# A change to a kernel

A Trainium2 kernel in raw Bass. Each change is traced through the code before it is run; then its result is given, and at the end why.

## The inputs

From the reference program:

~~~python
D_MODEL = 1024
BATCH = 1
SEQ = 1024
DEPTH = 1
D_MIX = D_MODEL
RET_HEADS = 8
RET_HEAD_DIM = 64
RET_WIDTH = RET_HEADS * RET_HEAD_DIM
RET_CHUNK = 128
ROPE_BASE = 10000.0
DSA_HEADS = 8
DSA_HEAD_DIM = 64
DSA_WIDTH = DSA_HEADS * DSA_HEAD_DIM
DSA_LATENT = 128
IDX_HEADS = 8
IDX_DIM = 64
IDX_TOPK_MAX = 256
Q_BLOCK = 128
PLE_DIM = 256
D_FF = -(-8 * D_MODEL // (3 * 256)) * 256
EPS = 1e-6
IN_COLS = 4 * RET_WIDTH + DSA_WIDTH + DSA_LATENT + IDX_HEADS * IDX_DIM + IDX_DIM + IDX_HEADS
kernel_name = "hymba_style_retention_dsa_hybrid"
_drawn_inputs = setup_inputs
def setup_inputs(seed: int = 0) -> dict:
    key = jax.random.key(seed)
    ks = jax.random.split(key, 24)
    f32 = jnp.float32
    def nrm(k, shape, fan_in):
        return jax.random.normal(k, shape, f32) * (fan_in ** -0.5)
    def gain(k, shape):
        return 1.0 + 0.02 * jax.random.normal(k, shape, f32)
    def bias(k, shape):
        return 0.02 * jax.random.normal(k, shape, f32)
    L = DEPTH
    x = jax.random.normal(ks[0], (BATCH, SEQ, D_MODEL), f32)
    p = jax.random.normal(ks[1], (DEPTH, BATCH, SEQ, PLE_DIM), f32)
    offsets = jax.random.randint(ks[2], (BATCH, 1), 0, 1024, dtype=jnp.int32)
    positions = offsets + jnp.arange(SEQ, dtype=jnp.int32)[None, :]
    return {
        "x": x,
        "p": p,
        "positions": positions,
        "pre_mix_g": gain(ks[3], (L, D_MODEL)),
        "w_in": nrm(ks[4], (L, D_MODEL, IN_COLS), D_MODEL),
        "ret_norm_g": gain(ks[5], (L, RET_HEADS, RET_HEAD_DIM)),
        "ret_norm_b": bias(ks[6], (L, RET_HEADS, RET_HEAD_DIM)),
        "kv_norm_g": gain(ks[7], (L, DSA_LATENT)),
        "idx_k_norm_g": gain(ks[8], (L, IDX_DIM)),
        "idx_k_norm_b": bias(ks[9], (L, IDX_DIM)),
        "w_uk": nrm(ks[10], (L, DSA_HEADS, DSA_HEAD_DIM, DSA_LATENT), DSA_HEAD_DIM),
        "w_uv": nrm(ks[11], (L, DSA_HEADS, DSA_LATENT, DSA_HEAD_DIM), DSA_LATENT),
        "w_out": nrm(ks[12], (L, D_MIX, D_MODEL), D_MIX),
        "post_mix_g": gain(ks[13], (L, D_MODEL)),
        "pre_ffn_g": gain(ks[14], (L, D_MODEL)),
        "w_ffn_gate": nrm(ks[15], (L, D_MODEL, D_FF), D_MODEL),
        "w_ffn_up": nrm(ks[16], (L, D_MODEL, D_FF), D_MODEL),
        "w_ffn_down": nrm(ks[17], (L, D_FF, D_MODEL), D_FF),
        "post_ffn_g": gain(ks[18], (L, D_MODEL)),
        "w_ple_up": nrm(ks[19], (L, PLE_DIM, D_MODEL), PLE_DIM),
        "w_ple_gate": nrm(ks[20], (L, D_MODEL, D_MODEL), D_MODEL),
        "ple_norm_g": gain(ks[21], (L, D_MODEL)),
    }
def setup_inputs(seed=0):
    import zlib
    import numpy as np
    out = dict(_drawn_inputs(seed))
    spreads = {}
    factors = {'ret_norm_g': 20.082,
     'ret_norm_b': 19.814,
     'kv_norm_g': 5.943,
     'idx_k_norm_g': 3.347,
     'idx_k_norm_b': 3.91,
     'post_mix_g': 3.679,
     'pre_ffn_g': 3.819,
     'post_ffn_g': 19.524,
     'ple_norm_g': 23.85}
    for name, (base, spread) in spreads.items():
        noise = np.random.default_rng([zlib.crc32(name.encode()), seed]).standard_normal(out[name].shape)
        drawn = base * np.exp(spread * noise) if base else spread * noise
        out[name] = __import__('jax').numpy.asarray(drawn.astype(out[name].dtype))
    for name, factor in factors.items():
        out[name] = (out[name] * factor).astype(out[name].dtype)
    return out
~~~

## The kernel

This version passes the check below. Parts that the changes do not touch are left out, as marked.

~~~python
from contextlib import ExitStack
import numpy as np
import concourse.bass as bass
from concourse import mybir
F32 = mybir.dt.float32
F32R = mybir.dt.float32r
I32 = mybir.dt.int32
ALU = mybir.AluOpType
ACT = mybir.ActivationFunctionType
AX = mybir.AxisListType
P = 128
S = 1024
D = 1024
RT = S // P
KT = D // P
H = 8
HD = 64
NP = H // 2
# ... lines 19 to 24 left out
SMALL = P + HD + H
RW = 640
RV, RG_ = 2 * P, 4 * P
# ... lines 28 to 31 left out
ROUNDS = TOPK // 8
UNROLL = 8
TWO_PI = 2.0 * np.pi
MAGIC = 12582912.0
PI_CAP = 3.1415925
# ... lines 37 to 49 stand in the diff
    c2 = float(np.float32(np.round(c2 * 2.0 ** 20) / 2.0 ** 20))
# ... lines 51 to 57 stand in the diff
    kb = 1024
    def sb(name, shape, at, dt=F32):
# ... lines 60 to 67 stand in the diff
    IKB = sb("ikb", [P, HD], 2.5)
    INV = sb("inv", [P, 32], 2.75)
    COS = sb("cos", [P, RT, 32], 3)
    SIN = sb("sin", [P, RT, 32], 4)
    RT2 = sb("rt2", [P, 256], 5)
# ... lines 73 to 78 stand in the diff
    for name, n in (("ss0", 8), ("v0", 8), ("rs0", 8), ("half", 16), ("ssn", 16), ("vn", 16), ("rsn", 16),
                    ("mu", 8), ("pos", 8), ("sum", 16), ("rsum", 16), ("nmax", 4), ("ssm", 8), ("vm", 8),
                    ("rsm", 8), ("ssf", 8), ("vf", 8), ("rsf", 8)):
        cols[name] = SML[:, at:at + n]
        at += n
# ... lines 84 to 92 left out
    AQ = sb("aq", [P, NP, S], 148)
# ... lines 94 to 102 left out
    NXM = sb("nxm", [P, RT, HD], 184)
    KN = sb("kn", [P, RT, P], 186)
    KH = sb("kh", [P, S], 192.5, F32R)
    KL = sb("kl", [P, S], 196.5, F32R)
    AC = sb("ac", [P, RT, SMALL], 200.5)
# ... lines 108 to 117 stand in the diff
    Y = sb("y", [P, RT, P], 12)
    RG = sb("rg", [P, 512], 16)
    RB = sb("rb", [P, 512], 18)
    YRT = [sb(f"yrt{i}", [P, S], a) for i, a in enumerate((168, 192.5, 196.5, 200.5))]
    WO = sb("wo", [P, KT, D], 76)
# ... lines 123 to 133 left out
    YDT = sb("ydt", [P, NP, P], 134)
# ... lines 135 to 137 left out
    FTH = [sb(f"fth{i}", [P, KT, 512], a, F32R) for i, a in enumerate((148, 44))]
    FTL = sb("ftl", [P, KT, S], 12, F32R)
    WR0 = [sb(f"wrf{j}", [P, KT, P], a) for j, a in enumerate((72, 108))]
    RAWS = [sb(f"raws{i}", [P, 2, KT, P], a) for i, a in enumerate((60, 164))]
# ... lines 142 to 144 left out
    GH = [sb(f"gh{i}", [P, KT, P], a, F32R) for i, a in enumerate((68, 108))]
    GL = [sb(f"gl{i}", [P, KT, P], a, F32R) for i, a in enumerate((60, 164))]
    UH = [sb(f"uh{i}", [P, 4, P], a, F32R) for i, a in enumerate((72, 136))]
    UL = [sb(f"ul{i}", [P, 4, P], a, F32R) for i, a in enumerate((66, 170))]
# ... lines 149 to 158 left out
    HBP = [sb(f"hbp{i}", [P, 2, 512], a) for i, a in enumerate((136, 108))]
    HBX = sb("hbx", [P, 4, S], 12)
    HB = [[HBX[:, 2 * j:2 * j + 2, 512:S] for j in range(2)],
# ... lines 162 to 165 left out
    RWA = [sb(f"ra{i}", [P, 512], a[0]) for i, a in enumerate(RING)]
    RWB = [sb(f"rb{i}", [P, 512], a[1]) for i, a in enumerate(RING)]
    AL = [sb(f"al{i}", [P, 512], a[0], F32R) for i, a in enumerate(RING)]
    BL = [sb(f"bl{i}", [P, 512], a[1], F32R) for i, a in enumerate(RING)]
    AH = [sb(f"ah{i}", [P, 512], a[2], F32R) for i, a in enumerate(RING)]
    BH = [sb(f"bh{i}", [P, 512], a[3], F32R) for i, a in enumerate(RING)]
    FO = sb("fo", [P, 2, RT, 512], 12)
# ... lines 173 to 182 left out
    XS = [[sb(f"xs{i}{j}", [P, 512], a) for j, a in enumerate(b)] for i, b in enumerate(((164, 166), (10, 74)))]
    X2H = [sb(f"x2h{i}", [P, KT, P], a, F32R) for i, a in enumerate((180, 196))]
    X2L = [sb(f"x2l{i}", [P, KT, P], a, F32R) for i, a in enumerate((184, 200))]
# ... lines 186 to 189 left out
    JK2 = sb("jk2", [P, 512], 204)
    JF = sb("jf", [P, D], 6)
    SMF = sb("smf", [P, 64], 206.25)
    PS = ctx.enter_context(nc.psum_tensor("ps", [P, 8 * 512], F32))
    def bank(i, n=512):
# ... lines 195 to 201 stand in the diff
        v_out load_cd load_tab load_pos load_const load_gin load_gain load_wuk load_wo
        load_retg load_pn st_x1""".split()
    s = {n: sem(n) for n in names}
    load_x = [sem(f"load_x{i}") for i in range(RT)]
    load_raw = [sem(f"load_raw{i}") for i in range(8)]
# ... lines 207 to 217 left out
    def pair(j, n=1024):
        return PS[:, 1024 * j:1024 * j + n]
# ... lines 220 to 237 left out
    def rounds_beside(t):
        b, h = divmod(t, H)
        return ROUND_HEADS[:BESIDE.get(b, 0)].count(h)
    HALF = (slice(0, HD), slice(HD, P))
    def query_cols(g):
        return slice(0, 512 - B0 * P) if g < KT + 4 else slice(512 - B0 * P, S - B0 * P)
    KEYS_AT = KT + 5
# ... lines 245 to 251 stand in the diff
    YR_STEP = {1: NP - 2, 9: NP - 1}
    def at_block(t, lag):
        b, h = divmod(t - lag, H)
        return b if h == H - 1 and 0 <= b < RT else None
    def ret_pair_due(n):
        hp, r = divmod(n - YR_LAG, RT)
        return hp - 2 if r == 0 and 2 <= hp < NP else None
    def at_half(t, lag):
        g, h = divmod(t - lag, 4)
        return g if h == 3 and 0 <= g < 2 * RT else None
    def ql_due(t):
        b, h = divmod(t + 4, H)
# ... lines 264 to 280 left out
    tp_at = {u: n for n, u in enumerate(tp_use)}
# ... lines 282 to 285 left out
    ROWS_IN_TURN = (4, 5, 6, 7, 0, 1, 2, 3)
# ... lines 287 to 346 left out
    def _(sp):
# ... lines 348 to 350 left out
        def proj_weights(n):
            c, k = divmod(n, KT)
# ... lines 353 to 360 left out
            elif c == 0:
                sp.dma_start(dst[:, 0:P], w[:, C_AC:C_AC + P]).then_inc(sm, 16)
                sp.dma_start(dst[:, P:SMALL], w[:, C_IK:C_IK + HD + H]).then_inc(sm, 16)
            elif c == 6:
                sp.dma_start(dst[:, :], w[:, C_AQ:C_AQ + 512]).then_inc(sm, 16)
            else:
                src = w[:, 0:4 * 512].rearrange("p (g c) -> p g c", g=4)[:, :, (c - 2) * P:(c - 1) * P]
                sp.dma_start(dst[:, :].rearrange("p (g c) -> p g c", g=4), src).then_inc(sm, 16)
        def store_retention(n):
            hp, r = divmod(n, RT)
            sp.wait_ge(s["p_rot"], n + 1)
            sp.dma_start(ret_dram[hp, r * P:(r + 1) * P, :], STG[n % 2][:, :]).then_inc(st_ret[n % 2], 16)
# ... lines 373 to 378 stand in the diff
        for n in range(4, KT):
            proj_weights(n)
        for r in range(2, 5):
            sp.dma_start(XN[r][:, :], x_t[:, r, :]).then_inc(load_x[r], 16)
        with nc.allow_non_contiguous_dma(reason="1024 positions, once"):
            sp.dma_start(POSI[:, :], positions[0].rearrange("(r p) -> p r", p=P)).then_inc(s["load_pos"], 16)
        sp.dma_start(INV[:, :], inv_freq).then_inc(s["load_pos"], 16)
# ... lines 386 to 390 left out
        for g in range(-4, LAST):
            if g + 12 < LAST:
                proj_weights(g + 12)
            if 0 <= g - 17 < NP * RT:
                store_retention(g - 17)
        sp.wait_ge(s["t_unit"], 6 * RT)
        for hp in range(NP):
            for i in range(2):
# ... lines 399 to 405 stand in the diff
                    sp.wait_ge(s["a_silu"], hp - 1)
                    sp.wait_ge(s["t_ro"], RT * (hp - 2) + (half + 1) * RT // 2)
                sp.dma_start(RP[hp % 2][:, rows, :], ret_dram[hp].rearrange("(r p) c -> p r c", p=P)[:, rows, :])\
                  .then_inc(load_rp[hp % 2][half], 16)
# ... lines 410 to 414 left out
        sp.wait_ge(s["p_zero"], 6)
        for h in range(H):
            j = HD * (h % 2)
            sp.dma_start(WUK[j:j + HD, h, :], w_uk[0, h]).then_inc(s["load_wuk"], 16)
            sp.dma_start(WUV[:, h, j:j + HD], w_uv[0, h]).then_inc(s["load_wuk"], 16)
        sp.wait_ge(s["v_y"], NP)
# ... lines 421 to 424 left out
        def gate_up(g):
            for j, w in enumerate((w_ffn_gate, w_ffn_up)):
                src = w[0].rearrange("(k p) f -> p k f", p=P)[:, :, tile_of(g) * P:(tile_of(g) + 1) * P]
                sp.dma_start(RAWS[g % 2][:, j, :, :], src).then_inc(load_wr[g % 2], 16)
        for b in range(RT):
            if b == RT - 2:
                sp.wait_ge(s["t_lg"], (RT - 1) * H)
                for j, w in enumerate((w_ffn_gate, w_ffn_up)):
# ... lines 433 to 438 left out
            sp.dma_start(x1_dram[b * P:(b + 1) * P, :], XR[b % 2][:, :]).then_inc(s["st_x1"], 16)
# ... lines 440 to 459 left out
        def down(n):
# ... lines 461 to 475 left out
            src = h_dram[phi + i][:, half, :] if kind == "h" else hs_dram[phi, i][:, half, :]
            sp.dma_start(RWA[n % DRING][:, :], src).then_inc(load_dr[n % DRING], 16)
            kind, i, dh = DOWN_COLS[m]
            if kind == "w":
                src = w_ffn_down[0, (phi + i) * P:(phi + i + 1) * P, dh * 512:(dh + 1) * 512]
            else:
                src = wt_dram[phi, i]
            sp.dma_start(RWB[n % DRING][:, :], src).then_inc(load_dr[n % DRING], 16)
# ... lines 484 to 498 left out
        for n in range(DRING, DSTEPS):
            down(n)
            if n == 7:
                sp.dma_start(WUR[:, :, :], w_ple_up[0].rearrange("(k p) d -> p k d", p=P)).then_inc(load_wg[0], 16)
# ... lines 503 to 505 left out
            if n in GATE_STEP:
                k = GATE_STEP.index(n)
                sp.dma_start(WGR[:, k, 1, :], w_ple_gate[0, k * P:(k + 1) * P, :]).then_inc(load_wg[k % 2], 16)
# ... lines 509 to 524 left out
    def _(pe):
# ... lines 526 to 556 left out
        def unit(g):
# ... lines 558 to 566 left out
            for k in range(KT):
# ... lines 568 to 571 left out
                if c in (1, 6):
                    m, half = u % 4, u // 4
                    cs, rs = slice(m * P, (m + 1) * P), slice(half * 512 + 512 - unit_width(g), (half + 1) * 512)
                    last = mm3(o, hi[:, k, cs], lo[:, k, cs], XTH[:, k, rs], XTL[:, k, rs], k == 0, k == KT - 1)
                else:
                    rs = slice(u * P, (u + 1) * P)
                    last = mm3(o, XTH[:, k, rs], XTL[:, k, rs], hi[:, k, 0:width(c)], lo[:, k, 0:width(c)],
# ... lines 579 to 589 left out
        def pair_bank(n):
            hp, r = divmod(n, RT)
# ... lines 592 to 595 left out
            if n >= 2:
                pe.wait_ge(s["a_rb"], n - 1)
            if ret_pair_due(n - RAHEAD - 1) is not None:
                pe.wait_ge(s["a_yrt"], ret_pair_due(n - RAHEAD - 1) + 1)
            rp, o = RP[hp % 2], bank(n % 2)
# ... lines 601 to 608 stand in the diff
            pe.wait_ge(s["a_rb"], n + 1)
            if n >= 2:
                pe.wait_ge(s["a_st"], n - 1)
# ... lines 612 to 633 stand in the diff
            pe.wait_ge(s["v_y"], hp + 1)
            pe.wait_ge(s["a_rb"], min((hp + 2) * RT + YR_LAG + RAHEAD + 1, NP * RT))
            for r in range(RT):
                m = pe.transpose(pair(0)[:, r * P:(r + 1) * P], Y[:, r, :], ID)
# ... lines 638 to 650 stand in the diff
            if tp_at[use] >= 1:
                pe.wait_ge(s["a_tp"], tp_at[use])
        def ms_free(use):
            a, v = ms_read(ms_at[use])
            if a:
# ... lines 656 to 658 left out
        def latent_queries(b, half):
            ms_free(("ql", b, half))
            for hh in range(4):
                h = 4 * half + hh
                m = pe.matmul(bank(7)[:, hh * P:(hh + 1) * P], WUK[:, h, :], AQ[:, h // 2, b * P:(b + 1) * P],
                              start=True, stop=True)
            m.then_inc(s["t_ms"], 1)
        def logits(t):
            b, h = divmod(t, H)
# ... lines 668 to 674 left out
            for k0 in range(0, keys, 512):
                k1 = min(k0 + 512, keys)
                m = pe.matmul(pair(t % 2)[:, k0:k1], QL[b % 2][:, h, :], CKVT[:, k0:k1], start=True, stop=True)
# ... lines 678 to 706 left out
        def pair_outputs_transposes(hp):
            pe.wait_ge(s["v_y"], hp + 1)
# ... lines 709 to 712 left out
            if hp < NP - 1:
                pe.wait_ge(s["t_tp"], tp_at[("yr", hp)] + 1)
                pe.sem_inc(s["t_yr"], 1)
        def out_projection(b, part):
# ... lines 717 to 720 left out
            for k in range(part * NP, (part + 1) * NP):
                src = YRT[k][:, b * P:(b + 1) * P] if k < NP else YDT[:, k - NP, :]
# ... lines 723 to 733 left out
        pe.wait_ge(s["a_yrt"], NP - 2)
        pe.wait_ge(s["a_rb"], NP * RT)
# ... lines 736 to 740 left out
        pe.wait_ge(s["a_o"], NP * RT)
# ... lines 742 to 856 left out
        def down(n):
# ... lines 858 to 860 left out
            for r in (0, 2, 1, 3) if n == 0 else range(4):
                if phi == 0:
                    down_bank_free(m, r)
                rs = slice(r * P, (r + 1) * P)
# ... lines 865 to 868 left out
        def x2_transposes(i):
# ... lines 870 to 874 left out
            for k in range(KT):
                src = FO[:, k // 4, ROWS_IN_TURN[i], k % 4 * P:(k % 4 + 1) * P]
# ... lines 877 to 892 left out
        def embed(i):
# ... lines 894 to 900 left out
            rs = slice(r * P, (r + 1) * P)
# ... lines 902 to 916 left out
    def _(act):
        sc = nc.scalar
        def square(r):
# ... lines 920 to 922 left out
            sc.activation(pair(3), XN[r][:, :], ACT.Square, accum_out=cols["ss0"][:, r:r + 1]).then_inc(s["a_sq"], 1)
        def x_hi(r):
            act.wait_ge(s["t_xt"], r + 1)
            sc.copy(XTH[:, :, r * P:(r + 1) * P], pair(1 + r % 2).rearrange("p (k c) -> p k c", k=KT))\
              .then_inc(s["a_xh"], 1)
        def w_hi(n):
            c, k = divmod(n, KT)
# ... lines 930 to 933 left out
            sc.copy(WBH[c % 2][:, k, 0:w], RAW[raw_slot(n)][:, 0:w]).then_inc(s["a_whi"], 1)
        def evacuate(g):
            c, u = divmod(g, KT)
            act.wait_ge(s["t_unit"], g + 1)
            o = bank(g % 2)
            m, half = u % 4, u // 4
            if c == 1:
                for h, j in enumerate(HALF):
                    ins = sc.copy(QS[j, 2 * m + h, query_cols(g)], bank(g % 2, unit_width(g))[j, :])
            elif c == 6:
                ins = sc.copy(AQ[:, m, half * 512:(half + 1) * 512], o)
            elif c == 0:
                ins = sc.copy(AC[:, u, :], o[:, 0:SMALL])
            else:
# ... lines 948 to 957 stand in the diff
                ins = sc.copy(STG[n % 2][:, RG_:RG_ + P], o[:, 3 * P:4 * P])
            ins.then_inc(s["a_ev"], 1)
        for r in range(RT + 5):
            if r < RT:
# ... lines 962 to 974 left out
        for g in range(KT, 2 * KT):
            w_hi(g + KT)
            evacuate(g)
            if g == KEYS_AT:
                act.wait_ge(s["t_nt"], 1)
                sc.copy(KH[:, :], pair(1)).then_inc(s["a_kh"], 1)
        def relu_scores(n):
            o = pair(1 + n % 2, (B0 + n // H + 1) * P)
# ... lines 983 to 986 left out
                relu_scores(n)
            if g + KT < LAST:
                w_hi(g + KT)
            evacuate(g)
# ... lines 991 to 1005 stand in the diff
                act.wait_ge(s["v_y"], hp - 1)
            act.wait_ge(s["t_ro"], n + 1)
            sc.copy(O[hp % 2][:, r, :], bank(6 + n % 2, P)).then_inc(s["a_o"], 1)
        def ret_gate(hp):
            for half in range(2):
                act.wait_ge(load_rp[hp % 2][half], 16 * (hp // 2 + 1))
            if hp >= 2:
                act.wait_ge(s["v_y"], hp - 1)
            sc.activation(SGR[hp % 2][:, :, :], RP[hp % 2][:, :, RG_:RG_ + P], ACT.Silu).then_inc(s["a_silu"], 1)
        def read_ret(hp):
            if hp == 0:
                for i in range(2):
                    act.wait_ge(st_ret[i], 16 * 4 * NP)
            act.wait_ge(s["t_yr"], hp + 1)
# ... lines 1020 to 1032 stand in the diff
                read_ret(ret_pair_due(n))
        def read_queries(b, half):
            n = ms_at[("ql", b, half)]
            act.wait_ge(s["t_ms"], n + 1)
            if b >= 2:
                act.wait_ge(s["t_lg"], H * (b - 1))
            sc.mul(QL[b % 2][:, 4 * half:4 * half + 4, :], bank(7).rearrange("p (h c) -> p h c", h=4), HD ** -0.5)\
              .then_inc(s["a_ms"], 1)
        def exponent(t):
            b, h = divmod(t, H)
# ... lines 1043 to 1050 left out
        def read_probs(t):
# ... lines 1052 to 1055 left out
            sc.copy(PT[t % 2][:, 0:keys], pair(2, keys)).then_inc(s["a_tp"], 1)
        def read_latent(g):
# ... lines 1058 to 1060 left out
            sc.copy(OTS[g % 2][:, :], bank(6)).then_inc(s["a_ots"], 1)
        def read_y(b):
# ... lines 1063 to 1065 left out
            sc.copy(YDT[:, :, :], bank(7).rearrange("p (k c) -> p k c", k=NP)).then_inc(s["a_ms"], 1)
        def read_mix(b):
# ... lines 1068 to 1070 left out
            sc.copy(MXS[:, :], pair(2)).then_inc(s["a_tp"], 1)
# ... lines 1072 to 1081 left out
        def read_ffn_rows(b):
            act.wait_ge(s["t_tp"], tp_at[("ft", b)] + 1)
            sc.copy(FTR[:, :, b * P:(b + 1) * P], pair(2).rearrange("p (k c) -> p k c", k=KT)).then_inc(s["a_tp"], 1)
        def rows_hi(half, k):
            sc.copy(FTH[half][:, k, :], FTR[:, k, half * 512:(half + 1) * 512]).then_inc(s["a_fth"], 1)
        def second_gate_hi():
# ... lines 1088 to 1090 left out
            sc.copy(WH[1][:, :, :, :], RAWS[1][:, :, :, :]).then_inc(s["a_gh"], 1)
        def sum_rows_hi(i):
# ... lines 1093 to 1099 left out
            sc.copy(TH[i][:, :, :], TS[i][:, :, :]).then_inc(s["a_fth"], 1)
        def weights_hi(g, part):
            slot = g % 2
            if part == 0:
# ... lines 1104 to 1111 left out
                sc.copy(GH[slot][:, :, :], RAWS[slot][:, 0, :, :]).then_inc(s["a_gh"], 1)
            elif part == 1:
# ... lines 1114 to 1118 left out
                sc.copy(SSH[slot][:, :, :, :], SS[slot][:, :, :, :]).then_inc(s["a_gh"], 1)
            else:
# ... lines 1121 to 1127 left out
                sc.copy(UH[slot][:, :, :], RAWS[slot][:, 1, 4:KT, :]).then_inc(s["a_gh"], 1)
        def silu_gate(f, half):
# ... lines 1130 to 1133 left out
            sc.activation(SG[half][:, :], bank(4 * f + 2 * half), ACT.Silu).then_inc(s["a_sg"], 1)
        def first_term(g):
# ... lines 1136 to 1138 left out
            sc.copy(S1B[:, :], bank(g % 2)).then_inc(s["a_sg"], 1)
        def silu_first(g):
            act.wait_ge(s["t_gu"], gu_at(g, 2))
            act.wait_ge(s["v_ht"], ev_at[("h1", g - 1)] if g > G0 else 4)
            sc.activation(SG[0][:, :], bank(g % 2), ACT.Silu).then_inc(s["a_sg"], 1)
# ... lines 1144 to 1152 left out
        sc.copy(CKVT[:, :], pair(0)).then_inc(s["a_nt"], 1)
        read_queries(0, 0)
        read_queries(0, 1)
        for t in range(STEPS + TAIL):
# ... lines 1157 to 1170 left out
            if t in YR_STEP:
                act.wait_ge(s["t_tp"], tp_at[("yr", YR_STEP[t])] + 1)
                sc.copy(YRT[YR_STEP[t]][:, :], pair(2)).then_inc(s["a_tp"], 1)
# ... lines 1174 to 1204 left out
        def down_hi(n):
# ... lines 1206 to 1214 left out
            sc.copy(AH[i][:, :], RWA[i][:, :]).then_inc(s["a_dhh"], 1)
            sc.copy(BH[i][:, :], RWB[i][:, :]).then_inc(s["a_dhh"], 1)
        def store_hidden(g):
            phi, j = divmod(g, 2)
            act.wait_ge(s["v_ht"], ev_at[("hidden", g, 1) if g < 2 else ("h2", g)])
            src = HBP[j][:, :, :] if phi == 0 else HB[phi % 2][j]
            act.dma_start(h_dram[tile_of(g)], src).then_inc(st_h[phi % 2], 16)
# ... lines 1222 to 1252 left out
        def square_into(use, src, col):
# ... lines 1254 to 1256 left out
            sc.activation(junk[:, :], src, ACT.Square, accum_out=SMF[:, col:col + 1]).then_inc(s["a_sqs"], 1)
# ... lines 1258 to 1267 left out
        def read_product(m, r):
# ... lines 1269 to 1271 left out
            sc.copy(FO[:, 0, 4 + r if m == 1 else r, :], bank(r)).then_inc(s["a_fo"], 1)
        def x2_hi(i):
# ... lines 1274 to 1278 left out
            sc.copy(X2H[i % 2][:, :, :], pair(2 + i % 2).rearrange("p (k c) -> p k c", k=KT)).then_inc(s["a_x2h"], 1)
        for n in range(4, DSTEPS):
# ... lines 1281 to 1285 left out
            if n == 10:
                act.wait_ge(load_wg[0], 16)
                sc.copy(WUH[:, :, :], WUR[:, :, :]).then_inc(s["a_wgh"], 1)
            if n in (14, 15):
                act.wait_ge(s["load_pn"], 16)
                act.wait_ge(s["move_wt"], wt_stored(FH - 2))
                sc.copy(PTH[:, n - 14, :], PTR[:, n - 14, :]).then_inc(s["a_pth"], 1)
# ... lines 1293 to 1301 left out
            if n - 3 in GATE_STEP:
                k = GATE_STEP.index(n - 3)
                act.wait_ge(load_wg[k % 2], 16 * (k // 2 + 2 - k % 2))
                sc.copy(WG[:, k, 0, :], WGR[:, k, 1, :]).then_inc(s["a_wgh"], 1)
# ... lines 1306 to 1309 left out
        for i in range(RT):
# ... lines 1311 to 1315 left out
            sc.activation(SGG[:, :], pair(0), ACT.Sigmoid).then_inc(s["a_sig"], 1)
# ... lines 1317 to 1321 left out
    def _(dve):
        v = nc.vector
        made = [0]
        def link(ins):
            made[0] += 1
            ins.then_inc(s["v_link"], 1)
            dve.wait_ge(s["v_link"], made[0])
# ... lines 1329 to 1334 left out
        def x_lo(r):
            dve.wait_ge(s["a_xh"], r + 1)
            rs = slice(r * P, (r + 1) * P)
            v.tensor_tensor(XTL[:, :, rs], pair(1 + r % 2).rearrange("p (k c) -> p k c", k=KT),
                            XTH[:, :, rs].bitcast(F32), ALU.subtract).then_inc(s["v_xl"], 1)
        def query_lo(g):
            dve.wait_ge(s["a_ev"], g + 1)
            for h, (j, i) in enumerate(zip(HALF, HALF[::-1])):
                q = QS[:, 2 * (g % 4) + h, query_cols(g)]
                ins = v.tensor_tensor(q[i, :], bank(g % 2, unit_width(g))[j, :], q[j, :].bitcast(F32), ALU.subtract)
# ... lines 1345 to 1348 left out
            link(v.tensor_copy(cols["pos"], POSI[:, :]))
            inv_b = INV[:, :].unsqueeze(1).to_broadcast([P, RT, 32])
            link(v.tensor_tensor(ANG[:, :, :], cols["pos"].unsqueeze(2).to_broadcast([P, RT, 32]), inv_b, ALU.mult))
# ... lines 1352 to 1378 left out
        def key_norms(step):
# ... lines 1380 to 1400 left out
            elif step == 4:
                v.tensor_tensor(KN[:, :, 0:HD], NXM[:, :, :], rows(IKB, HD), ALU.add)
                v.tensor_tensor(KN[:, :, HD:P], NXM[:, :, :], rows(IKB, HD), ALU.add).then_inc(s["v_kn"], 1)
# ... lines 1404 to 1406 left out
            elif step == 6:
                dve.wait_ge(s["a_kh"], 1)
                v.tensor_tensor(KL[:, :], pair(1), KH[:, :].bitcast(F32), ALU.subtract).then_inc(s["v_kl"], 1)
# ... lines 1410 to 1412 left out
        def add_head(n):
# ... lines 1414 to 1416 left out
            if h:
                dve.wait_ge(s["v_acc"], n)
                ins = v.scalar_tensor_tensor(sc_b, o, WI[:, b, h:h + 1], sc_b, ALU.mult, ALU.add)
# ... lines 1420 to 1454 left out
        def ret_center(hp):
# ... lines 1456 to 1459 left out
            dve.wait_ge(s["a_o"], RT * (hp + 1))
# ... lines 1461 to 1465 left out
            v.tensor_scalar(cols["vn"], cols["ssn"], 1.0 / HD, EPS, ALU.mult, ALU.add).then_inc(s["v_lnv"], 1)
        def ret_scale(hp, step):
            o = O[hp % 2][:, :, :]
            gain = (RG, RB)[step == 2][:, hp * P:(hp + 1) * P].unsqueeze(1).to_broadcast([P, RT, P])
            if step == 0:
                dve.wait_ge(s["p_lnr"], hp + 1)
# ... lines 1472 to 1475 left out
            else:
                dve.wait_ge(s["a_silu"], hp + 1)
                if hp >= 1:
                    dve.wait_ge(s["t_yr"], hp)
                v.tensor_tensor(Y[:, :, :], o, SGR[hp % 2][:, :, :], ALU.mult).then_inc(s["v_y"], 1)
# ... lines 1481 to 1486 left out
        for hp in range(NP - 1):
# ... lines 1488 to 1526 left out
        def add_mix(b):
            dve.wait_ge(load_xr[b % 2], 16 * (b // 2 + 1))
            v.tensor_tensor(XR[b % 2][:, :], XR[b % 2][:, :], MXS[:, :], ALU.add).then_inc(s["v_x1"], 1)
# ... lines 1530 to 1535 left out
        def rows_lo(half, k):
            rs = slice(half * 512, (half + 1) * 512)
# ... lines 1538 to 1546 left out
        def first_gate_lo():
            dve.wait_ge(s["a_gh"], 1)
            for j in range(2):
                ins = v.tensor_tensor(WL[0][:, j, :, :], WR0[j][:, :, :], WH[0][:, j, :, :].bitcast(F32), ALU.subtract)
# ... lines 1551 to 1560 left out
        def sum_row(i, part):
            if i == 1 and part < 2:
# ... lines 1563 to 1569 left out
                ins = v.tensor_tensor(TS[1][:, :, cs], second_rows(K0, cs), FTH[0][:, K0, cs].bitcast(F32), ALU.subtract)
            elif i == 1:
                dve.wait_ge(s["v_ts"], 3)
                ins = v.tensor_tensor(TS[1][:, :, :], TS[1][:, :, :], FTL[:, K0, 0:512].bitcast(F32), ALU.subtract)
            elif i == 3:
                cs = (EARLY_COLS, LATE_COLS)[part]
                ins = v.tensor_tensor(TS[3][:, :, cs], second_rows(K1, cs), second_rows(K0, cs), ALU.subtract)
            elif i == 2:
                dve.wait_ge(s["v_ts"], 4)
                ins = v.tensor_tensor(TS[2][:, :, :], second_rows(K1, slice(0, 512)), TS[1][:, :, :], ALU.subtract)
            elif part == 0:
                dve.wait_ge(s["v_ts"], 6)
                ins = v.tensor_tensor(TS[4][:, :, :], FTH[0][:, K1, :].bitcast(F32), TS[2][:, :, :], ALU.subtract)
            else:
                dve.wait_ge(s["v_ts"], 7)
                ins = v.tensor_tensor(TS[4][:, :, :], TS[4][:, :, :], FTL[:, K1, 0:512].bitcast(F32), ALU.add)
# ... lines 1586 to 1591 left out
        def weight_sums(g):
# ... lines 1593 to 1601 left out
            v.tensor_tensor(ss[:, 0, :, :], a21, a22, ALU.add).then_inc(s["v_ws"], 1)
# ... lines 1603 to 1617 left out
        def row_half(name, g):
# ... lines 1619 to 1621 left out
            if name == "u2":
# ... lines 1623 to 1626 left out
                ins = v.tensor_tensor(u2, c, s1, ALU.add)
            elif name == "u3":
# ... lines 1629 to 1634 left out
                ins = v.tensor_tensor(U3B[:, :], c, s1, ALU.add)
            elif name == "c22":
# ... lines 1637 to 1639 left out
                ins = v.tensor_tensor(hb2, b, U3B[:, :], ALU.add)
            elif name == "c21":
                dve.wait_ge(s["t_gu"], gu_at(g, 4))
                ins = v.tensor_tensor(hb1, c, s1, ALU.add)
            elif name == "h1":
                after("c21", g)
                dve.wait_ge(s["a_sg"], sg_at[("sg1", g)])
                ins = v.tensor_tensor(hb1, hb1, SG[0][:, :], ALU.mult)
            elif name == "c12":
                dve.wait_ge(s["t_gu"], gu_at(g, 3))
                after("u2", g)
                ins = v.tensor_tensor(u2, b, u2, ALU.add)
            else:
                dve.wait_ge(s["a_sg"], sg_at[("sg2", g)])
                after("c22", g)
                ins = v.tensor_tensor(hb2, hb2, u2, ALU.mult)
# ... lines 1656 to 1712 left out
        def row_sums(phi):
# ... lines 1714 to 1719 left out
            v.tensor_tensor(o[1][:, 1, :], a[0][:, 1, :], a[1][:, 1, :], ALU.add).then_inc(s["v_hs"], 1)
# ... lines 1721 to 1768 left out
        def read_sum(m, r):
# ... lines 1770 to 1785 left out
            v.tensor_tensor(dst, o, other, ALU.add).then_inc(s["v_fo"], 1)
# ... lines 1787 to 1792 left out
        def make_x2(i):
# ... lines 1794 to 1798 left out
            for dh in range(2):
# ... lines 1800 to 1802 left out
                ins = v.tensor_tensor(half, half, XS[i % 2][dh][:, :], ALU.add)
# ... lines 1804 to 1842 left out
        for i in range(RT):
# ... lines 1844 to 1849 left out
            v.tensor_tensor(UU[i % 2][:, :], pair(1), SGG[:, :], ALU.mult).then_inc(s["v_u"], 1)
# ... lines 1851 to 1865 left out
    def _(pool):
        g_ = nc.gpsimd
        made = [0]
        def link(ins):
            made[0] += 1
            ins.then_inc(s["p_link"], 1)
            pool.wait_ge(s["p_link"], made[0])
# ... lines 1873 to 1891 left out
        g_.affine_select(out=TRI[:, P:2 * P], in_=TRI[:, P:2 * P], compare_op=ALU.is_ge, fill=MASKED, base=0,
                         pattern=[[-1, P]], channel_multiplier=1).then_inc(s["p_tri"], 1)
# ... lines 1894 to 1899 left out
        for i in range(2):
            g_.memset(STG[i][:, RV:RG_], 0.0).then_inc(s["p_zero"], 1)
        def causal(b):
            pool.wait_ge(s["v_acc"], H * (b - B0 + 1))
            diag = SC[b - B0][:, b * P:(b + 1) * P]
            g_.affine_select(out=diag, in_=diag, compare_op=ALU.is_ge, fill=NONCAUSAL, base=0,
                             pattern=[[-1, P]], channel_multiplier=1).then_inc(s["p_caus"], 1)
        def rotate(n):
            r = n % RT
            st = STG[n % 2]
# ... lines 1910 to 1914 left out
            x8 = st[:, 0:256].rearrange("p (g c) -> p g c", c=32)
            x4, a4, b4 = (a.rearrange("p (g a c) -> p g a c", a=2, c=32) for a in (st[:, 0:256], RT1[:, :], RT2[:, :]))
            cos8 = COS[:, r, :].unsqueeze(1).to_broadcast([P, 8, 32])
            sin4 = SIN[:, r, :].unsqueeze(1).to_broadcast([P, 4, 32])
            g_.tensor_tensor(RT1[:, :].rearrange("p (g c) -> p g c", c=32), x8, cos8, ALU.mult)
            g_.tensor_tensor(b4[:, :, 0, :], x4[:, :, 1, :], sin4, ALU.mult)
            link(g_.tensor_tensor(b4[:, :, 1, :], x4[:, :, 0, :], sin4, ALU.mult))
            g_.tensor_tensor(x4[:, :, 0, :], a4[:, :, 0, :], b4[:, :, 0, :], ALU.subtract)
            g_.tensor_tensor(x4[:, :, 1, :], a4[:, :, 1, :], b4[:, :, 1, :], ALU.add).then_inc(s["p_rot"], 1)
        for g in range(2 * KT, LAST):
            if g + KT < LAST:
                w_lo(g + KT)
            if g < 6 * KT:
                rotate(g - 2 * KT)
# ... lines 1929 to 1961 stand in the diff
                rsqrt(cols["rsn"], cols["vn"]).then_inc(s["p_lnr"], 1)
            if n == (NP - 1) * RT + 1:
                pool.wait_ge(s["t_ro"], (NP - 1) * RT)
                g_.memset(WUK[:, :, :], 0.0).then_inc(s["p_zero"], 1)
                g_.memset(WUV[:, :, :], 0.0).then_inc(s["p_zero"], 1)
        pool.wait_ge(s["v_lnv"], NP)
        rsqrt(cols["rsn"], cols["vn"]).then_inc(s["p_lnr"], 1)
# ... lines 1969 to 1986 left out
_INS = ["x", "p", "positions", "pre_mix_g", "w_in", "ret_norm_g", "ret_norm_b", "kv_norm_g", "idx_k_norm_g",
        "idx_k_norm_b", "w_uk", "w_uv", "w_out", "post_mix_g", "pre_ffn_g", "w_ffn_gate", "w_ffn_up",
        "w_ffn_down", "post_ffn_g", "w_ple_up", "w_ple_gate", "ple_norm_g"]
def kernel(**inputs):
    import concourse.bacc as bacc
# ... lines 1992 to 1999 stand in the diff
        arrays[f"in_{name}"] = a
        args.append(nc.dram_tensor(f"in_{name}", a.shape, mybir.dt.from_np(a.dtype), kind="ExternalInput").ap())
    args.append(nc.dram_tensor("out_0", (1, S, D), F32, kind="ExternalOutput").ap())
    args.append(nc.dram_tensor("x1_rows", (S, D), F32, kind="Internal").ap())
    args.append(nc.dram_tensor("ret_rows", (NP, S, RW), F32, kind="Internal").ap())
# ... lines 2005 to 2010 left out
~~~

## The check

Each version is built for the chip and then run in the instruction-level simulator with its race detector on. The run must end, and the outputs must be finite and agree with the reference within bounds. A version can fail by a data race, a semaphore race, a deadlock, NaN or inf, wrong values, a read of memory that it has not written, or a refusal by the build. The simulator fills memory that was never written with NaN and refuses most reads of bytes that still belong to an earlier tile.

## Change 1, to the kernel above

~~~diff
--- before.py
+++ after.py
@@ -37,13 +37,9 @@
 def shape_tables():
     inv_freq = (1.0 / (10000.0 ** (np.arange(0, HD, 2, dtype=np.float64) / HD))).astype(np.float32)
     g = 1.0 - 2.0 ** (-5.0 - np.arange(H, dtype=np.float64))
-    i = np.arange(P, dtype=np.float64)[:, None]
-    q_scale = g[None, :] ** (i + 1.0)
-    k_scale = g[None, :] ** (-(i + 1.0)) * HD ** -0.5
-    small = np.concatenate([q_scale, k_scale, np.eye(P)], axis=1).astype(np.float32)
-    same_head = np.kron(np.eye(2), np.ones((HD, HD)))
-    chunk_decay = same_head[:, None, :] * np.repeat((g ** P).reshape(NP, 2), HD, axis=1)[None]
-    return np.tile(inv_freq, (P, 1)), small, chunk_decay.astype(np.float32)
+    pos = np.arange(P, dtype=np.float64)[:, None, None] + 1.0 + P * (np.arange(RT) - RT // 2)[None, :, None]
+    scales = np.concatenate([g ** pos, g ** -pos * HD ** -0.5], axis=2).astype(np.float32)
+    return np.tile(inv_freq, (P, 1)), np.eye(P, dtype=np.float32), scales
 def cody_waite():
     c1 = 6.28125
     c2 = float(np.float32(TWO_PI - c1))
@@ -51,7 +47,7 @@
     return c1, c2, float(np.float32(TWO_PI - c1 - c2))
 def build(nc, x, p, positions, pre_mix_g, w_in, ret_norm_g, ret_norm_b, kv_norm_g, idx_k_norm_g,
           idx_k_norm_b, w_uk, w_uv, w_out, post_mix_g, pre_ffn_g, w_ffn_gate, w_ffn_up, w_ffn_down,
-          post_ffn_g, w_ple_up, w_ple_gate, ple_norm_g, inv_freq, small_tab, decay_tab, out, x1_dram, ret_dram,
+          post_ffn_g, w_ple_up, w_ple_gate, ple_norm_g, inv_freq, small_tab, scale_tab, out, x1_dram, ret_dram,
           h_dram, hs_dram, wt_dram):
     ctx = ExitStack()
     base = 16512
@@ -60,8 +56,8 @@
         return nc.alloc_sbuf_tensor_at(name, shape, dt, offset=base + int(at * kb))
     def sem(name):
         return nc.alloc_semaphore(name)
-    TAB = sb("tab", [P, 2 * H + P], 0)
-    QSC, KSC, ID = TAB[:, 0:H], TAB[:, H:2 * H], TAB[:, 2 * H:]
+    TAB = sb("tab", [P, P], 0)
+    ID = TAB[:, :]
     SML = sb("sml", [P, 256], 0.75)
     KVG = sb("kvg", [P, P], 1.75)
     IKG = sb("ikg", [P, HD], 2.25)
@@ -73,6 +69,7 @@
     TRI = sb("tri", [P, 2 * P], 6)
     WI = sb("wi", [P, RT, H], 7)
     M8 = sb("m8", [P, 8], 7.25)
+    SCL = sb("scl", [P, RT, 2 * H], 7.5)
     POSI = sb("posi", [P, RT], 7.3125, I32)
     cols = {}
     at = 0
@@ -108,10 +105,9 @@
     STG = [sb(f"stg{i}", [P, RW], 200.5 + 2.5 * i) for i in range(2)]
     RT1 = sb("rt1", [P, 256], 205.5)
     RP = [sb(f"rp{i}", [P, RT, RW], 108 + 20 * i) for i in range(2)]
-    QKT = [sb("qkt0", [P, RT, 384], 60), sb("qkt1", [P, RT, 384], 24)]
-    ST = [sb(f"st{i}", [P, 256], 36 + i) for i in range(2)]
+    QKT = [sb("qkt0", [P, RT, 256], 60), sb("qkt1", [P, RT, 256], 24)]
+    ST = [sb(f"st{i}", [P, 256], 36 + i) for i in range(3)]
     RST = [sb("rst0", [P, RT, P], 72), sb("rst1", [P, RT, P], 54)]
-    CD = sb("cd", [P, NP, P], 38)
     O = [sb(f"o{i}", [P, RT, P], 42 + 4 * i) for i in range(2)]
     SGR = [sb("sgr0", [P, RT, P], 50), sb("sgr1", [P, RT, P], 172)]
     PT1 = sb("pt1", [P, RT, P], 20)
@@ -195,7 +191,7 @@
         return PS[:, 512 * i:512 * i + n]
     names = """a_sq v_var p_rs v_xn t_xt a_xh v_xl v_ang a_trig a_whi v_qlo a_kh v_kl p_wlo t_unit a_ev
         v_link p_link v_nrm p_nrs v_kn v_ac t_nt a_nt t_ix a_rl v_acc p_caus v_mask p_tri p_rot
-        t_rb a_rb p_rst t_sc a_st p_st t_ro a_o a_silu p_zero v_lnv p_lnr v_y t_yr a_yrt
+        t_rb a_rb t_sc a_st p_st t_ro a_o a_silu p_zero v_lnv p_lnr v_y t_yr a_yrt
         t_lg v_lm a_ex t_tp a_tp t_pv a_ots t_ms a_ms v_ms a_mss v_mv p_mr v_x1 a_fss v_fv p_fr v_fn
         a_fth v_ftl v_ts v_tl v_ws v_hs v_wt move_wt a_gh v_gl t_gu a_sg v_ht a_dhh v_dhl t_dn a_fo v_fo
         a_wgh v_wgl a_pth v_ptl a_sqs v_wv p_wr v_x2 t_x2 a_x2h v_x2l t_gt t_em a_sig v_u v_uv p_ur
@@ -245,7 +241,7 @@
     LAST = NCH * KT
     YR_LAG = 3
     RAHEAD = 3
-    SAHEAD = 2
+    RO_LAG = 2
     STEPS = RT * H
     ADD_LAG, SQ_LAG, FV_LAG, FN_LAG, FT_LAG = 7, 8, 9, 10, 11
     TAIL = FT_LAG + 1
@@ -373,6 +369,7 @@
         sp.dma_start(XN[0][:, :], x_t[:, 0, :]).then_inc(load_x[0], 16)
         row_gain(GIN, pre_mix_g, "load_gin")
         sp.dma_start(TAB[:, :], small_tab).then_inc(s["load_tab"], 16)
+        sp.dma_start(SCL[:, :, :], scale_tab).then_inc(s["load_cd"], 16)
         for n in range(4):
             proj_weights(n)
         sp.dma_start(XN[1][:, :], x_t[:, 1, :]).then_inc(load_x[1], 16)
@@ -399,7 +396,6 @@
                 sp.wait_ge(st_ret[i], 16 * 4 * (hp + 1))
             if hp == 1:
                 sp.wait_ge(s["t_unit"], LAST)
-                sp.dma_start(CD[:, :, :], decay_tab).then_inc(s["load_cd"], 16)
             for half in range(2):
                 rows = slice(half * RT // 2, (half + 1) * RT // 2)
                 if hp >= 2:
@@ -601,8 +597,10 @@
             pe.transpose(o[:, 0:P], rp[:, r, 0:P], ID)
             m = pe.transpose(o[:, P:2 * P], rp[:, r, P:2 * P], ID)
             if r < RT - 1:
+                if n >= 1:
+                    pe.wait_ge(s["a_rb"], n)
                 v01 = rp[:, r, RV:RV + 384].rearrange("p (h c) -> p h c", h=2)[:, :, 0:HD]
-                m = pe.matmul(o[:, 2 * P:3 * P], rp[:, r, P:2 * P], v01, start=True, stop=True)
+                m = pe.matmul(bank(4, P), rp[:, r, P:2 * P], v01, start=(r == 0), stop=True, skip_group_check=(r > 0))
             m.then_inc(s["t_rb"], 1)
         def scores(n):
             hp, r = divmod(n, RT)
@@ -612,22 +610,20 @@
             for h in range(2):
                 j = slice(HD * h, HD * h + HD)
                 qk = QKT[hp % 2]
-                m = pe.matmul(bank(2 + 2 * (n % 2) + h, P), qk[j, r, P:2 * P], qk[j, r, 0:P],
+                m = pe.matmul(bank(2 + h)[:, n % 2 * P:(n % 2 + 1) * P], qk[j, r, P:2 * P], qk[j, r, 0:P],
                               start=True, stop=True)
             m.then_inc(s["t_sc"], 1)
         def ret_out(n):
             hp, r = divmod(n, RT)
             pe.wait_ge(s["p_st"], n + 1)
-            if r > 0:
-                pe.wait_ge(s["p_rst"], hp * (RT - 1) + r)
-            else:
+            if n == 0:
                 pe.wait_ge(s["p_zero"], 4)
             if n >= 2:
                 pe.wait_ge(s["a_o"], n - 1)
             o = bank(6 + n % 2, P)
             pe.matmul(o, QKT[hp % 2][:, r, 0:P], RST[hp % 2][:, r, :], start=True, stop=False)
             for h in range(2):
-                m = pe.matmul(o, ST[n % 2][:, h * P:(h + 1) * P], RP[hp % 2][:, r, RV + h * P:RV + (h + 1) * P],
+                m = pe.matmul(o, ST[n % 3][:, h * P:(h + 1) * P], RP[hp % 2][:, r, RV + h * P:RV + (h + 1) * P],
                               start=False, stop=(h == 1))
             m.then_inc(s["t_ro"], 1)
         def ret_transpose(hp):
@@ -638,13 +634,13 @@
             m.then_inc(s["t_yr"], 1)
         for n in range(RAHEAD):
             pair_bank(n)
-        for n in range(NP * RT + 1):
+        for n in range(NP * RT + RO_LAG):
             if n + RAHEAD < NP * RT:
                 pair_bank(n + RAHEAD)
             if n < NP * RT:
                 scores(n)
-            if n >= 1:
-                ret_out(n - 1)
+            if n >= RO_LAG:
+                ret_out(n - RO_LAG)
             if ret_pair_due(n) is not None:
                 ret_transpose(ret_pair_due(n))
         def tp_free(use):
@@ -948,10 +944,12 @@
                 n, hp = g - 2 * KT, c - 2
                 if n == 0:
                     act.wait_ge(s["p_zero"], 2)
+                    act.wait_ge(s["load_cd"], 16)
                 if n >= 2:
                     act.wait_ge(st_ret[n % 2], 16 * (n // 2))
                 for j in range(4):
-                    col = (QSC if j < 2 else KSC)[:, 2 * hp + j % 2:2 * hp + j % 2 + 1]
+                    c0 = H * (j // 2) + 2 * hp + j % 2
+                    col = SCL[:, n % RT, c0:c0 + 1]
                     sc.activation(STG[n % 2][:, j * HD:(j + 1) * HD], o[:, j * HD:(j + 1) * HD], ACT.Copy, scale=col)
                 v01 = STG[n % 2][:, RV:RV + 384].rearrange("p (h c) -> p h c", h=2)[:, :, 0:HD]
                 sc.copy(v01, o[:, 2 * P:3 * P].rearrange("p (h c) -> p h c", h=2))
@@ -991,15 +989,21 @@
         def read_pair_bank(n):
             hp, r = divmod(n, RT)
             act.wait_ge(s["t_rb"], n + 1)
-            w = 3 * P if r < RT - 1 else 2 * P
-            sc.copy(QKT[hp % 2][:, r, 0:w], bank(n % 2, w)).then_inc(s["a_rb"], 1)
+            if r == 0 and hp < 2:
+                act.wait_ge(s["p_zero"], 3 + hp)
+            if r == 0 and hp >= 2:
+                act.wait_ge(s["t_ro"], RT * (hp - 1))
+            ins = sc.copy(QKT[hp % 2][:, r, :], bank(n % 2, 2 * P))
+            if r < RT - 1:
+                for h, j in enumerate(HALF):
+                    ins = sc.copy(RST[hp % 2][j, r + 1, j], bank(4, P)[j, j])
+            ins.then_inc(s["a_rb"], 1)
         def read_scores(n):
             act.wait_ge(s["t_sc"], n + 1)
-            if n >= 2:
-                act.wait_ge(s["t_ro"], n - 1)
-            b0 = 1024 * (1 + n % 2)
-            src = PS[:, b0:b0 + 1024].rearrange("p (h i) -> p h i", h=2)[:, :, 0:P]
-            sc.copy(ST[n % 2][:, :].rearrange("p (h i) -> p h i", h=2), src).then_inc(s["a_st"], 1)
+            if n >= 3:
+                act.wait_ge(s["t_ro"], n - 2)
+            src = pair(1).rearrange("p (h i) -> p h i", h=2)[:, :, n % 2 * P:(n % 2 + 1) * P]
+            sc.copy(ST[n % 3][:, :].rearrange("p (h i) -> p h i", h=2), src).then_inc(s["a_st"], 1)
         def read_out(n):
             hp, r = divmod(n, RT)
             if r == 0 and hp >= 2:
@@ -1020,13 +1024,13 @@
             sc.copy(YRT[hp][:, :], pair(0)).then_inc(s["a_yrt"], 1)
         for n in range(RAHEAD):
             read_pair_bank(n)
-        for n in range(NP * RT + 1):
+        for n in range(NP * RT + RO_LAG):
             if n + RAHEAD < NP * RT:
                 read_pair_bank(n + RAHEAD)
             if n < NP * RT:
                 read_scores(n)
-            if n >= 1:
-                read_out(n - 1)
+            if n >= RO_LAG:
+                read_out(n - RO_LAG)
             if n % RT == 2:
                 ret_gate(n // RT)
             if ret_pair_due(n) is not None:
@@ -1929,33 +1933,16 @@
             for n in items(g):
                 if n % H == H - 1:
                     causal(B0 + n // H)
-        def next_state(n):
-            hp, r = divmod(n, RT)
-            pool.wait_ge(s["a_rb"], n + 1)
-            if r == 0 and hp >= 2:
-                pool.wait_ge(s["t_ro"], RT * (hp - 1))
-            kv, rs = QKT[hp % 2][:, r, 2 * P:3 * P], RST[hp % 2]
-            link(g_.tensor_tensor(rs[:, r + 1, :], rs[:, r, :], kv, ALU.add))
-            ins = g_.tensor_tensor(rs[:, r + 1, :], rs[:, r + 1, :], CD[:, hp, :], ALU.mult)
-            ins.then_inc(s["p_rst"], 1)
-            pool.wait_ge(s["p_rst"], hp * (RT - 1) + r + 1)
         def causal_scores(n):
             pool.wait_ge(s["a_st"], n + 1)
-            st = ST[n % 2][:, :].rearrange("p (h i) -> p h i", h=2)
+            st = ST[n % 3][:, :].rearrange("p (h i) -> p h i", h=2)
             g_.affine_select(out=st, in_=st, compare_op=ALU.is_ge, fill=0.0, base=0,
                              pattern=[[0, 2], [1, P]], channel_multiplier=-1).then_inc(s["p_st"], 1)
         pool.wait_ge(s["t_unit"], LAST)
         for i in range(2):
             g_.memset(RST[i][:, :, :], 0.0).then_inc(s["p_zero"], 1)
-        pool.wait_ge(s["p_zero"], 4)
-        pool.wait_ge(s["load_cd"], 16)
-        for n in range(SAHEAD):
-            next_state(n)
         for n in range(NP * RT):
             hp, r = divmod(n, RT)
-            m = n + SAHEAD
-            if m < NP * RT and m % RT < RT - 1:
-                next_state(m)
             causal_scores(n)
             if r == RT - 2 and hp >= 1:
                 pool.wait_ge(s["v_lnv"], hp)
@@ -1992,8 +1979,8 @@
     from concourse.bass_utils import run_bass_kernel_spmd
     nc = bacc.Bacc("TRN2", target_bir_lowering=False, num_devices=1)
     arrays, args = {}, []
-    inv_freq, small, decay = shape_tables()
-    for name, a in [(n, inputs[n]) for n in _INS] + [("inv_freq", inv_freq), ("small_tab", small), ("decay_tab", decay)]:
+    inv_freq, small, scales = shape_tables()
+    for name, a in [(n, inputs[n]) for n in _INS] + [("inv_freq", inv_freq), ("small_tab", small), ("scale_tab", scales)]:
         if name == "p":
             a = np.swapaxes(a, 2, 3)
         a = np.ascontiguousarray(a)
~~~

### Trace

1. The hunks in order.
- `shape_tables`: `small_tab` becomes the identity; new `scales` [128, 8, 16] with `pos = i + 1 + 128*(r - 4)`.
- `build`: `decay_tab` renamed `scale_tab`.
- `TAB` shrinks to [128, 128]; new `SCL` at 7.5 KiB.
- `QKT` narrows to 256 columns; `ST` gets a third slot at 38 KiB; `CD` goes.
- Semaphore `p_rst` goes; `SAHEAD` is replaced by `RO_LAG = 2`.
- SP: `SCL` load on `load_cd`; `CD` load removed.
- `pair_bank`: the k^T v matmul accumulates in bank 4, new wait `a_rb >= n`.
- `scores`: writes banks 2 and 3, column half `n % 2`.
- `ret_out`: `p_rst` wait gone, `ST[n % 3]`; the loop lags by 2.
- `evacuate`: scale from `SCL`, wait on `load_cd`.
- `read_pair_bank`: also copies bank 4 into `RST`; `read_scores` reads `pair(1)`; ACT loop lags by 2.
- Pool: `next_state` and its waits removed; `ST[n % 3]`.
- `kernel`: passes `scales`.

2. Arithmetic. `pos` runs from 1 - 512 = -511 to 128 + 384 = 512. The smallest g is 1 - 1/32; ln g is about -0.03175, so the extreme factor is e^16.25, about 1.1e7, finite in fp32. q scaled by g^pos_q and k by g^-pos_k gives g^(pos_q - pos_k) over the whole sequence, so a plain running sum of k^T v serves as state. Column `c0 = 8*(j//2) + 2*hp + j%2` picks q scales 0..7 and k scales 8..15; `n % RT` is the row tile. The indices fit [8, 16].

3. `SCL` space and order. 8*16*4 = 512 B, so 7.5 to 8.0 KiB; `POSI` ends at 7.3125 KiB + 32 B = 7.34 KiB. Tensors from 8 KiB are in lines left out. One DMA increments `load_cd` by 16, and `act.wait_ge(s["load_cd"], 16)` at n == 0 precedes the first use. `ST[2]` is 1 KiB at 38, inside the 2 KiB that `CD` held; its first write, `read_scores(2)`, follows `a_rb` and thereby `p_zero >= 3`, which the pool raises after `t_unit >= LAST`.

4. Bank 4. `pair_bank(n)` with r < 7 waits `a_rb >= n`, the last copy of `read_pair_bank(n-1)`. For r = 0, hp >= 1, that covers the r = 6 read two trips back as well. The ACT read follows `t_rb >= n+1`, which rides on the matmul. Does another `start=True` clear the bits of bank 4? Scores now use banks 2 and 3, `ret_out` 6 and 7, `ret_transpose` banks 0 and 1. None touches bank 4. The Trainium skill, "PSUM — Partial Sum Buffer", allows a synchronised read of a partial sum and says `last_mm` changes nothing. The operands are SBUF, the output fp32 PSUM, 128 columns.

5. `RST`. Row 0 and the off-diagonal blocks come from the pool memsets, `p_zero` increments 3 and 4. ACT waits `p_zero >= 3 + hp` before its first write. Whether memsets between (SP waits for 6, from two memsets here, two `RST`, two `WUK`/`WUV`) disturb the count: 2 + 2 + 2 = 6, consistent. `ret_out(0)` waits `p_zero >= 4`. `RST[hp%2][:, r]` is written in `read_pair_bank(n-1)`; PE has already waited `a_rb >= n+1` in `scores(n)`. Overwrite for hp >= 2 waits `t_ro >= 8*(hp-1)`: `read_pair_bank(16)` sits at ACT trip 13 and needs `ret_out(7)` from PE trip 9. The old pool waits on `a_rb`, `t_ro`, `load_cd` guarded only `next_state`, and these lines take their place.

6. `ST` ring. `read_scores(n)` waits `t_ro >= n-2`, that is `ret_out(n-3)`, the last reader of slot n % 3; n = 3 needs `t_ro >= 1`. `ret_out(n)` waits `p_st >= n+1`. That wait also orders `causal_scores(n-3)` before the rewrite.

7. Progress. PE trip n: `pair_bank(n+3)` needs `a_rb >= n+3`, from ACT trip n-1 (its first item); `scores(n)`; `ret_out(n-2)` needs `p_st >= n-1` and `a_o >= n-3` (`read_out(n-4)`, ACT trip n-2). ACT trip n needs `t_rb >= n+4`, `t_sc >= n+1`, `t_ro >= n-1`, all from PE trip n. `ret_transpose(0)` at trip 19 waits `a_rb >= 23`, `read_pair_bank(22)` at ACT trip 19, which needs only `pair_bank(22)` issued earlier in that trip. Last trips 32 and 33 issue `ret_out(30)`, `ret_out(31)`; `a_o` reaches 32. No cycle shows in the printed lines.

8. Banks 2 and 3. Before, `bank(2 + 2*(n%2) + h)` alternated banks 2,3 and 4,5. Now every trip writes banks 2 and 3: n even columns 0..127, n odd 128..255, all 128 partitions. `read_scores(n)` reads both banks at the columns of n. The only `a_st` wait in `scores(n)` is `a_st >= n-1`, which covers `read_scores(n-2)`. Is `read_scores(n-1)` ordered before `scores(n)` by another route?
- `scores(1)`: no `a_st` wait, since n < 2. It waits `a_rb >= 2`. Ahead of it PE runs `pair_bank(4)`, waiting `a_rb >= 3` and, new, `a_rb >= 4`.
- `a_rb` reaches 4 at `read_pair_bank(3)`, ACT trip 0. ACT order there is `read_pair_bank(3)`, then `read_scores(0)`. The increment comes before the read of the scores.
- So after `a_rb = 4`, ACT starts `read_scores(0)` on banks 2 and 3 (`t_sc >= 1` from PE trip 0), while PE issues two transposes, one matmul and then `scores(1)` into banks 2 and 3.
- Middle trip 10: `scores(10)` waits `a_st >= 9`, `read_scores(8)`; `pair_bank(13)` waits `a_rb >= 13`, the first item of ACT trip 9; `ret_out(7)` in trip 9 waits `p_st >= 8`, `read_scores(7)`, and `a_o >= 6`, `read_out(5)` at ACT trip 7. None reaches `read_scores(9)`.
- Last trip 31: no `pair_bank`; `a_st >= 30` covers `read_scores(29)` only.
Lines 592 to 595 of `pair_bank` are left out; every printed wait stops short of `read_scores(n-1)`.

9. Does the column split make step 8 safe? The bytes are disjoint, but the bank and quadrants are the same. The Trainium skill, "PSUM — Partial Sum Buffer", states that a TensorE write and a ScalarE read in one bank and quadrant collide even at disjoint columns, and that guarding must be by bank and quadrant. The pair is therefore a bank conflict with no semaphore between them. The two heads are different row tiles and write different banks, 2 and 3, so that rule is kept.

10. Weighing. Values, `RST` initialisation, the `ST` ring and progress close on printed waits. The unordered pair `read_scores(0)` and `scores(1)` on banks 2 and 3 exists on every schedule and repeats each trip. Ahead of it in time stand only smaller risks: an objection to `skip_group_check` or to the mid-group read of bank 4, and unseen tensors near `SCL`, none shown by printed lines. The forecast is a PSUM bank conflict reported as a data race at the second scores trip.

Verdict before the run: it fails with a data race (chance of passing: 17 in 100).

### Result

The version failed with a data race.

~~~text
PsumBankConflict: PSUM bank conflict (core 0): PE WRITE(ps) and the earlier Activation READ(ps) both use PSUM bank 2, partitions 0-31, and nothing orders them: the earlier instruction is Activation instruction #360 and engine PE is only synchronized with Activation instructions through #359.
Prior Instruction I-9116 : ACT TensorCopy wait:S[t_sc]>=1 out=[dt.float32@st0_112_set:[[256, 128], [1, 256]]] in=[dt.float32@ps_set+1024:[[4096, 128], [512, 2], [1, 128]]]  update:S[a_st]++1
Current Instruction I-2923 :  PE Matmult wait:S[a_rb]>=2 out=[dt.float32@ps_set+1152:[[4096, 128], [1, 128]]] in=[dt.float32@qkt0_110_set+256:[[2048, 64], [1, 128]], dt.float32@qkt0_110_set+384:[[2048, 64], [1, 128]]] start_tensor_calc=True stop_tensor_calc=True tile_size=(64, 128) tile_position=(0, 0) 
~~~

## Trying a fix

Step 8 found this fault: Activation #360 is `read_scores(0)` on PSUM bank 2, the PE matmul is `scores(1)`, and the sync through #359 is its `a_rb` wait. `scores(n)` must wait for `a_st >= n`, because bank 4's running state leaves no second bank pair.

~~~diff
--- before.py
+++ after.py
@@ -606,6 +606,6 @@
             hp, r = divmod(n, RT)
             pe.wait_ge(s["a_rb"], n + 1)
-            if n >= 2:
-                pe.wait_ge(s["a_st"], n - 1)
+            if n >= 1:
+                pe.wait_ge(s["a_st"], n)
             for h in range(2):
                 j = slice(HD * h, HD * h + HD)
~~~

The wait now covers `read_scores(n-1)`, the last reader of banks 2 and 3, for every n from 1 to 31. That read runs in ACT trip n-1 and needs `t_sc >= n` and `t_ro >= n-3`, both from earlier PE trips, so no cycle appears. Bank 4 already waits `a_rb >= n`. What remains is a fault hidden until now in later trips or in tensors of the left-out lines, which weighs less. Chance of passing: 86 in 100.

The patched version passed the check.

The run confirms that `a_st >= n` orders `read_scores(n-1)` before `scores(n)`; the patched version was not run on a chip. It cures the fault without excess order, giving up the overlap of that read with the next scores matmuls. One correction to "its `a_rb` wait": in `scores(1)` that is `a_rb >= 2`; #359 likely comes from `pair_bank(4)`, which waits `a_rb >= 4`.

## Why change 1 failed

The deciding rule comes from the Trainium skill, "PSUM — Partial Sum Buffer": a TensorE write and a ScalarE read in one bank and quadrant collide even at disjoint columns. Before the change `bank(2 + 2 * (n % 2) + h, P)` alternated banks 2,3 and 4,5, so a wait two trips back sufficed. On a chip, where the two overlap in time, the collision error and wrong read data would follow (not run).

The trace in hindsight. Steps 8 and 9 decided it: step 8 by following the waits, step 9 by the bank and quadrant rule. Steps 8 and 10 overreach for two trips. `pair_bank(23)` and `pair_bank(31)` wait on `a_yrt`, which `read_ret` raises at the end of ACT trips 19 and 27, after `read_scores(19)` and `read_scores(27)`. So `scores(20)` and `scores(28)` are ordered, and the claims that every printed wait stops short of `read_scores(n-1)` and that the pair repeats each trip are false there. Step 8 also places the two transposes of `pair_bank(4)` after `a_rb = 4`; they precede that wait, and only the matmul follows it.

Steps 3 and 10 left the neighbours of `SCL` to left-out lines and missed the printed `JF`, which spans 6 to 10 KiB and overlaps `SCL` (its uses are left out). Step 5 counted `p_zero` over the printed memsets with other pool lines left out, and step 8 rested on the left-out waits of `pair_bank`. The message settles the last: they do not order the pair. The build accepted `skip_group_check`. The patched version keeps `SCL`, the `RST` waits, the `ST` ring and the mid-group accumulator read in bank 4, and it passed, which settles those doubts in the simulator.

To carry over. When a change folds a PSUM double buffer from alternating banks into column halves of one bank, check that the writer's wait reaches the reader of the trip just before. A wait two trips back protects alternating banks, not halves of the same bank and quadrant.
